# A change to a kernel

A Trainium2 kernel in raw Bass. Each change is traced through the code before it is run; then its result is given, and at the end why.

## The inputs

From the reference program:

~~~python
D_MODEL = 1024
BATCH = 1
SEQ = 512
DEPTH = 2
N_MIXERS = 2
EPS = 1e-6
ATTN_HEADS = 16
ATTN_KV_HEADS = 4
ATTN_HEAD_DIM = D_MODEL // ATTN_HEADS
ATTN_GROUP = ATTN_HEADS // ATTN_KV_HEADS
WINDOW = 128
BLOCK = 128
ROPE_THETA = 500000.0
ROPE_DIM = ATTN_HEAD_DIM // 4
Q_W = ATTN_HEADS * ATTN_HEAD_DIM
KV_W = ATTN_KV_HEADS * ATTN_HEAD_DIM
MEM_LEN = 256
MEM_HEADS = 4
MEM_HEAD_DIM = 128
MEM_W = MEM_HEADS * MEM_HEAD_DIM
LRU_WIDTH = D_MODEL
LRU_BLOCKS = 8
LRU_BLOCK_DIM = LRU_WIDTH // LRU_BLOCKS
LRU_C = 8.0
CONV_WIDTH = 4
CONV_LEFT = (CONV_WIDTH - 1) // 2
ATTN_IN_W = Q_W + 2 * KV_W + MEM_W
LRU_IN_W = 2 * LRU_WIDTH + MEM_W
MIX_OUT_W = Q_W + MEM_W
D_FF = 4 * D_MODEL
NEG = -1e30
GRID_W = 64
WIN_H_MAX = 8
WIN_W = 16
COL_BLOCK = 16
COL_SLAB = 32
NA_HEADS = 8
NA_HEAD_DIM = 64
NA_WIDTH = NA_HEADS * NA_HEAD_DIM
GLA_HEADS = 4
GLA_DK = 64
GLA_DV = 128
GLA_QK_WIDTH = GLA_HEADS * GLA_DK
GLA_V_WIDTH = GLA_HEADS * GLA_DV
GLA_GATE_RANK = 16
GLA_TAU = 16.0
def setup_inputs(seed=0):
    out = dict(first_inputs(seed))
    for name, value in second_inputs(seed + 1).items():
        if name != "x":
            out[name + "_2"] = value
    return out
def setup_inputs(seed=0):
    import zlib
    import numpy as np
    out = dict(_drawn_inputs(seed))
    spreads = {}
    factors = {'mem_norm': 7.019,
     'attn_sinks': 8.0,
     'lru_ba': 36.867,
     'lru_bx': 8.0,
     'ffn1_norm_2': 4.528,
     'na_rpb_2': 3.245,
     'na_gain_2': 16.299,
     'gla_gain_2': 27.004,
     'ffn2_norm_2': 6.389,
     'b_gate_f_2': 2.939,
     'b_gate_b_2': 2.746}
    for name, (base, spread) in spreads.items():
        noise = np.random.default_rng([zlib.crc32(name.encode()), seed]).standard_normal(out[name].shape)
        drawn = base * np.exp(spread * noise) if base else spread * noise
        out[name] = __import__('jax').numpy.asarray(drawn.astype(out[name].dtype))
    for name, factor in factors.items():
        out[name] = (out[name] * factor).astype(out[name].dtype)
    return out
~~~

## The kernel

This version passes the check below. Parts that the changes do not touch are left out, as marked.

~~~python
import itertools
import math
import numpy as np
import concourse.bass as bass
from concourse import mybir
F32 = mybir.dt.float32
F32R = mybir.dt.float32r
I32 = mybir.dt.int32
U8 = mybir.dt.uint8
ALU = mybir.AluOpType
ACT = mybir.ActivationFunctionType
AX_X = mybir.AxisListType.X
P = 128
# ... lines 14 to 22 left out
WIN_HEADS, WIN_KV, WIN_GROUP, WIN_D = 16, 4, 4, 64
# ... lines 24 to 49 left out
    def __init__(self, name, kind, slabs, tiles, blocks, layer=None, group=None, norm=None, next_norm=None, src=None,
                 alpha=None, last=False, tile0=0):
        self.name, self.kind, self.slabs, self.tiles, self.blocks = name, kind, slabs, tiles, blocks
# ... lines 53 to 56 left out
        self.last = last
# ... lines 58 to 89 left out
    at = dict(slab=0, hid=0, swi=0)
    for p in ph:
        p.at = dict(at)
# ... lines 93 to 106 left out
BY_NAME = {_p.name: _p for _p in PHASES}
MEM_SLAB = BY_NAME["memk0"].at["slab"]
# ... lines 109 to 135 left out
def program(nc, a, out):
    def sem(name):
        return nc.alloc_semaphore(name)
    base = 16512
    KB = 1024
    def at(name, shape, dt, off):
        return nc.alloc_sbuf_tensor_at(name, [P] + shape, dt, offset=base + off)
    o_x, o_xg, o_raw, o_spl, o_mem, o_big, o_const = (0, 16 * KB, 48 * KB, 64 * KB, 96 * KB, 112 * KB, 192 * KB)
    x = at("x", [DT, S], F32, o_x)
    xg_hi = at("xg_hi", [DT, S], F32R, o_xg)
    xg_lo = at("xg_lo", [DT, S], F32R, o_xg + 16 * KB)
    w_raw = at("w_raw", [2, SLAB_T * P], F32, o_raw)
    w_hi = at("w_hi", [2, SLAB_T * P], F32R, o_spl)
    w_lo = at("w_lo", [2, SLAB_T * P], F32R, o_spl + 16 * KB)
    eps_ones = at("eps_ones", [P], F32, o_mem)
    mk = [at(f"mk{l}", [MEM_HEADS, MEM], F32, o_mem + 8 * l * KB) for l in range(DEPTH)]
    mv = [at(f"mv{l}", [MEM // P, MEM_HEADS * MEM_D], F32, o_mem + (8 * l + 4) * KB) for l in range(DEPTH)]
    wg_lru = at("wg_lru", [4, 4 * P], F32, o_mem)
    hid_hi = at("hid_hi", [16, S], F32R, o_big)
    hid_lo = at("hid_lo", [16, S], F32R, o_big + 32 * KB)
    mem_raw = at("mem_raw", [DT, MEM], F32, o_big + 56 * KB)
    mem_hi = at("mem_hi", [DT, MEM], F32R, o_big + 48 * KB)
    mem_lo = at("mem_lo", [DT, MEM], F32R, o_big + 72 * KB)
    mem_sq = at("mem_sq", [DT, MEM], F32, o_big + 64 * KB)
    x_sq = at("x_sq", [DT, S], F32, o_big + 64 * KB)
    proj = at("proj", [24, S], F32, o_big)
    mixA_hi = at("mixA_hi", [12, S], F32R, o_big + 32 * KB)
    mixA_lo = at("mixA_lo", [12, S], F32R, o_big + 56 * KB)
    mixL_hi = at("mixL_hi", [DT, S], F32R, o_big)
    mixL_lo = at("mixL_lo", [DT, S], F32R, o_big + 16 * KB)
    mixM_hi = at("mixM_hi", [4, S], F32R, o_big + 32 * KB)
    mixM_lo = at("mixM_lo", [4, S], F32R, o_big + 40 * KB)
    mixN_hi = at("mixN_hi", [4, S], F32R, o_big + 72 * KB)
    mixN_lo = at("mixN_lo", [NCB, 8, P], F32R, o_big + 16 * KB)
    mixG_hi = at("mixG_hi", [4, S], F32R, o_big)
    mixG_lo = at("mixG_lo", [4, S], F32R, o_big + 40 * KB)
    rope_cos = at("rope_cos", [S], F32, o_big + 32 * KB)
    rope_sin = at("rope_sin", [S], F32, o_big + 34 * KB)
    rope_pos = at("rope_pos", [S], I32, o_big + 36 * KB)
    rope_ang = at("rope_ang", [S], F32, o_big + 38 * KB)
    rope_k = at("rope_k", [S], F32, o_big + 40 * KB)
    rope_r = at("rope_r", [2, S], F32, o_big + 42 * KB)
    vtok_w = at("vtok_w", [SB, WIN_KV * WIN_D], F32, o_big + 20 * KB)
    sc = at("sc", [2, 4, 384], F32, o_xg)
    pt = at("pt", [2, 3, BANK], F32, o_xg + 12 * KB)
    sc_first = [at("sc_first0", [4, 256], F32, o_big + 62 * KB), at("sc_first1", [4, 384], F32, o_big + 66 * KB)]
    sc_m = at("sc_m", [2, 2, 256], F32, o_xg)
    pt_m = at("pt_m", [2, 2, 2, P], F32, o_xg + 4 * KB)
    att = at("att", [GLA_HEADS, SB * SB, P], F32, o_big)
    dec = at("dec", [3, 2, 2, S], F32, o_big + 32 * KB)
    gqk = at("gqk", [4, S], F32, o_big + 56 * KB)
    nv = at("nv", [4, S], F32, o_big + 64 * KB)
    nq = at("nq", [4, S], F32, o_big + 72 * KB)
    vtok_g = at("vtok_g", [SB, GLA_HEADS * GLA_DV], F32, o_big + 32 * KB)
    gy = at("gy", [2, 2, S], F32, o_big + 40 * KB)
    gl = at("gl", [2, 2, S], F32, o_big + 48 * KB)
    gfin = at("gfin", [GLA_HEADS, S], F32, o_big + 40 * KB)
    gsq = at("gsq", [GLA_HEADS, S], F32, o_big + 48 * KB)
    vgat = at("vgat", [NCB, 4, 256], F32, o_big)
    o_all = at("o_all", [NCB, BANK], F32, o_big + 8 * KB)
    vtok_n = at("vtok_n", [NCB, 2, BANK], F32, o_big + 16 * KB)
    pt_n = at("pt_n", [2, 2, BANK], F32, o_big + 32 * KB)
    sc_n = at("sc_n", [2, 4, 256], F32, o_big + 48 * KB)
    nk = at("nk", [4, S], F32, o_big + 56 * KB)
    nsq = at("nsq", [S], F32, o_big + 64 * KB)
    rpb = at("rpb", [NA_HEADS, ROWS, BW], F32, o_mem)
    gla_mask = at("gla_mask", [len(LEVELS), P], U8, o_mem + 12 * KB)
    mask_raw = at("mask_raw", [len(LEVELS), P], I32, o_mem)
    ginv = at("ginv", [S], F32, o_mem + 14 * KB)
    code = at("code", [P], F32, o_mem + 14 * KB)
    codew = at("codew", [DT, CODES], F32, o_big + 64 * KB)
    wgate = at("wgate", [2, 256], F32, o_big + 66 * KB)
    gsum = at("gsum", [2, 2, S], F32, -8 * KB)
    xc = at("xc", [3, S], F32, o_big + 64 * KB)
    l_t = at("l_t", [2, 2, S], F32, o_big + 48 * KB)
    l_v = at("l_v", [2, 2, S], F32, o_big + 56 * KB)
    l_e = at("l_e", [2, 2, S], F32, o_big + 70 * KB)
    c = [o_const]
    def const(name, shape, dt=F32):
        size = int(np.prod(shape)) * mybir.dt.size(dt)
        t = at(name, shape, dt, c[0])
        c[0] += (size + 31) // 32 * 32
        return t
    ident = const("ident", [P])
    ones = const("ones", [P])
    vec = const("vec", [NVEC])
    r_bc = const("r_bc", [S])
    l_y = at("l_y", [2, S], F32, c[0])
    gv = at("gv", [4, S], F32, c[0])
    bias_n = at("bias_n", [2, 4, ROWS * SLAB_C], F32, c[0])
    ssq = const("ssq", [S])
# ... lines 227 to 237 left out
    rec = const("rec", [4])
# ... lines 239 to 254 left out
    ps = nc.alloc_psum_tensor("ps", [P, 8, BANK], F32)
# ... lines 256 to 262 left out
    setup = sem("setup")
    hi_done = sem("hi_done")
    lo_done = sem("lo_done")
    mm_done = sem("mm_done")
    evac = sem("evac")
    mv_mm = sem("mv_mm")
    mem_sq_done = sem("mem_sq_done")
    mem_ss = sem("mem_ss")
    mem_rt = sem("mem_rt")
    mem_r = sem("mem_r")
    mem_g = sem("mem_g")
    mem_h = sem("mem_h")
    mem_ready = sem("mem_ready")
    first_hi = sem("first_hi")
    first_lo = sem("first_lo")
    xg_h = sem("xg_h")
    xg_ready = sem("xg_ready")
    sq_done = sem("sq_done")
    ssq_ready = sem("ssq_ready")
    xsq_done = sem("xsq_done")
    mem_add = sem("mem_add")
    end_sq = sem("end_sq")
    end_rt = sem("end_rt")
    end_r = sem("end_r")
    end_bc = sem("end_bc")
    ss_mm = sem("ss_mm")
    ss_rt = sem("ss_rt")
    r_ready = sem("r_ready")
    silu_done = sem("silu_done")
    hval = sem("hval")
    hid_h = sem("hid_h")
    hid_ready = sem("hid_ready")
    s_ready = sem("s_ready")
    s_read = sem("s_read")
    mx_done = sem("mx_done")
    nm_ready = sem("nm_ready")
    sm_ready = sem("sm_ready")
    exp_done = sem("exp_done")
    esink_done = sem("esink_done")
    pt_psum = sem("pt_psum")
    pt_ready = sem("pt_ready")
    o_psum = sem("o_psum")
    den_done = sem("den_done")
    rec_read = sem("rec_read")
    rec_done = sem("rec_done")
    o_ready = sem("o_ready")
    ot_psum = sem("ot_psum")
    ot_hi = sem("ot_hi")
    ot_ready = sem("ot_ready")
    rope_step = sem("rope_step")
    rope_sc = sem("rope_sc")
    rope_in = sem("rope_in")
    rope_t = sem("rope_t")
    rope_u = sem("rope_u")
    rope_done = sem("rope_done")
    vt_psum = sem("vt_psum")
    vt_ready = sem("vt_ready")
    rpb_in = sem("rpb_in")
    b2_in = sem("b2_in")
    mask_ready = sem("mask_ready")
    vg_ready = sem("vg_ready")
    bias_ready = sem("bias_ready")
    nss_done = sem("nss_done")
    nvar_done = sem("nvar_done")
    npow_done = sem("npow_done")
    on_ready = sem("on_ready")
    cw_in = sem("cw_in")
    cw_ready = sem("cw_ready")
    code_mm = sem("code_mm")
    code_ready = sem("code_ready")
    z_mm = sem("z_mm")
    gy_done = sem("gy_done")
    gl_done = sem("gl_done")
    ga_done = sem("ga_done")
    gs_done = sem("gs_done")
    gprep = sem("gprep")
    diff_done = sem("diff_done")
    dec_done = sem("dec_done")
    fac_ready = sem("fac_ready")
    a_psum = sem("a_psum")
    a_read = sem("a_read")
    go_psum = sem("go_psum")
    gsq_done = sem("gsq_done")
    gss_psum = sem("gss_psum")
    grt_done = sem("grt_done")
    gr_done = sem("gr_done")
    gmid_done = sem("gmid_done")
    gr_mm = sem("gr_mm")
    gy_raw = sem("gy_raw")
# ... lines 352 to 396 left out
    Q = 4
# ... lines 398 to 402 left out
    def window_units():
        us = []
        for pair, half, b in itertools.product(range(2), range(2), range(SB)):
            u = Unit()
            kbs = [k for k in (b - 1, b, b + 1) if 0 <= k < SB]
            u.nk, u.d, u.kind, u.wide, u.nh, u.s_bank = len(kbs), WIN_D, "window", True, 4, 0
            k0 = kbs[0] * P
            heads = [(g, 2 * half + i) for g in range(2) for i in range(2)]
            u.q = [proj[g * WIN_D:(g + 1) * WIN_D, pair * 4 + i, b * P:(b + 1) * P] for g, i in heads]
            u.k = [proj[g * WIN_D:(g + 1) * WIN_D, 8 + pair, k0:k0 + u.nk * P] for g, i in heads]
            u.mask = win_mask[:, (kbs[0] - b + 1) * P:(kbs[0] - b + 1 + u.nk) * P]\
                .unsqueeze(1).to_broadcast([P, 2, u.nk * P])
            u.scale = WIN_D ** -0.5
            u.v = [[vtok_w[:, kb, (2 * pair + g) * WIN_D:(2 * pair + g + 1) * WIN_D] for g in range(2)] for kb in kbs]
            u.sink = (2 * pair + half) * 4
            u.pt_bank, u.o_bank, u.o_col, u.ot_bank, u.ot_col = 4, 7, 0, 7, 256
# ... lines 419 to 424 left out
    def memory_units(l):
# ... lines 426 to 428 left out
        for b, h0 in itertools.product(range(SB), range(0, MEM_HEADS, nh)):
# ... lines 430 to 435 left out
            u.s_bank, u.pt_bank, u.o_bank, u.ot_bank = ((0, 4, 2, 3), (4, 5, 6, 6))[l]
            u.wide, u.o_col, u.ot_col = False, 0, 256 * l
# ... lines 438 to 442 left out
    def near_units(l):
        us = []
        for half in range(2):
            for j in range(NCB):
# ... lines 447 to 461 left out
                u.pt_bank, u.o_bank, u.ot_bank = 2, 4, 5
                u.wide, u.o_col, u.ot_col = False, 0, 0
# ... lines 464 to 468 left out
    SECTIONS = {"window": window_units() + memory_units(0), "mem1": memory_units(1),
                "near0": near_units(0), "near1": near_units(1)}
    un = fin = 0
    for name, us in SECTIONS.items():
# ... lines 473 to 514 left out
    NVT["window"], NVT["gla0"], NVT["near0"], NVT["gla1"], NVT["near1"] = 0, 2, 2 + 2, 2 + 6, 2 + 8
# ... lines 516 to 527 left out
    M1 = SECTIONS["mem1"]
# ... lines 529 to 536 left out
    def _(sp):
# ... lines 538 to 544 left out
        sp.dma_start(ident[:], a["ident"]).then_inc(const_in, 16)
        sp.dma_start(na_mask[:], a["na_mask"]).then_inc(const_in, 16)
        for p in PHASES:
            w = p.tiles * P
            if p.name == "in1_1":
                sp.wait_ge(o_psum, SECTIONS["window"][-1].n + 1)
                sp.dma_start(wg_lru[:], a["gates"][:, 0:4].rearrange("p n w -> p n w")).then_inc(wg_in[0], 16)
                for j in range(p.slabs):
                    s = MIX_IN + j
                    sp.wait_ge(lo_done, s - 1)
                    sp.dma_start(w_raw[:, s % 2, :], a["in1_1"][j]).then_inc(slab_in[s % 2], 16)
                    if 5 <= j < 9:
                        sp.wait_ge(g_mm, j - 4)
                        sp.dma_start(wg_lru[:, j - 5, :], a["gates"][:, j - 1]).then_inc(wg_in[j - 4], 16)
                continue
            with sp.Fori(1 if p.name == "in1_0" else 0, p.slabs // 2) as i:
                for q in range(2):
                    sp.wait_ge(lo_done, 2 * i + (p.at["slab"] + q - 1))
                    sp.dma_start(w_raw[:, q, 0:w], a[p.name][bass.ds(2 * i + q, 1)].rearrange("s p w -> (s p) w"))\
                        .then_inc(slab_in[q], 16)
        for m in range(DT):
            sp.wait_ge(out_done, m + 1)
            sp.dma_start(out[m], x[:, m, :]).then_inc(out_st, 16)
        sp.wait_ge(out_st, 16 * DT)
    @blk.gpsimd
    def _(pool):
        pool.memset(neg_half[:], -0.5).then_inc(half_set, 1)
        pool.wait_ge(evac, EV0 + Q)
        pool.wait_ge(mem_in, 16)
        pool.tensor_tensor(mem_sq[:], mem_raw[:], mem_raw[:], ALU.mult).then_inc(mem_add, 1)
        for step, half in enumerate((4, 2, 1)):
            pool.wait_ge(mem_add, step + 1)
            pool.tensor_tensor(mem_sq[:, 0:half, :], mem_sq[:, 0:half, :], mem_sq[:, half:2 * half, :], ALU.add)\
                .then_inc(mem_sq_done if half == 1 else mem_add, 1)
        def rope_halves(n):
            if n == 0:
                pool.wait_ge(rope_sc, 1)
            else:
                pool.wait_ge(rope_t, 2 * n)
            pool.wait_ge(evac, EV0 + Q * (n + 2))
            t0 = ROPE_TILES[2 * n]
            for lane in (0, WIN_D):
                for to, src in ((lane, lane + 8), (lane + 8, lane)):
                    pool.dma_start(rope_r[to:to + 8, :, :], proj[src:src + 8, t0:t0 + 2, :]).then_inc(rope_in, 16)
        for n in range(len(ROPE_TILES) // 2):
            rope_halves(n)
        def tile(m):
            return x[:, bass.ds(m, 1), :].rearrange("p a s -> p (a s)")
        def sq_base(n):
            return (DT - 1) * (n - 1) - 4 * (n > gained(MIX_NEXT))
        def squares(n, wait, own=DT):
            pool.wait_ge(ss_mm, n)
            wait(0)
            pool.tensor_tensor(ssq[:], x[:, 0, :], x[:, 0, :], ALU.mult).then_inc(ssq_ready, 1)
            with pool.Fori(1, own) as m:
                wait(m)
                pool.wait_ge(ssq_ready, m + DT * n)
                pool.tensor_tensor(sq[:], tile(m), tile(m), ALU.mult).then_inc(sq_done, 1)
                pool.wait_ge(sq_done, m + sq_base(n))
                pool.tensor_tensor(ssq[:], ssq[:], sq[:], ALU.add).then_inc(ssq_ready, 1)
        def two_squares(n, wait):
            pool.wait_ge(vec_in, 16)
            pool.wait_ge(ss_mm, n)
            step = 1
            for m in range(DT):
                wait(m)
                if m == 0:
                    pool.memset(eps_ones[:], EPS).then_inc(mid_step, 1)
                t = mid_sq if m else ssq[:]
                if m:
                    pool.wait_ge(ssq_ready, m + DT * n)
                pool.tensor_scalar(t, x[:, m, :], v("norm", DT * MID + m), 1.0, ALU.mult, ALU.mult).then_inc(mid_step, 1)
                step += 1
                pool.wait_ge(mid_step, step)
                if m:
                    pool.tensor_tensor(t, t, t, ALU.mult).then_inc(mid_step, 1)
                    step += 1
                    pool.wait_ge(mid_step, step)
                    pool.tensor_tensor(ssq[:], ssq[:], t, ALU.add).then_inc(ssq_ready, 1)
                else:
                    pool.tensor_tensor(t, t, t, ALU.mult).then_inc(ssq_ready, 1)
                if m:
                    pool.wait_ge(mid_ss_ready, m)
                    pool.tensor_tensor(sq[:], x[:, m, :], x[:, m, :], ALU.mult).then_inc(sq_done, 1)
                    pool.wait_ge(sq_done, m + sq_base(n))
                    pool.tensor_tensor(mid_ss, mid_ss, sq[:], ALU.add).then_inc(mid_ss_ready, 1)
                else:
                    pool.tensor_tensor(mid_ss, x[:, m, :], x[:, m, :], ALU.mult).then_inc(mid_ss_ready, 1)
        def load_tables(p, l):
            wait_all_dense(pool, p.at["slab"])
# ... lines 635 to 649 left out
        def exponents(l):
            pool.wait_ge(gs_done, l + 1)
            for s, H in enumerate(STEPS):
                if s == 0:
                    continue
                if s >= 3:
                    pool.wait_ge(a_psum, 2 * NPROD * l + 2 * (LAST_OF[s - 3] + 1))
                for part in range(2):
                    to = dec[:, s % 3, part].rearrange("p f s -> p (f s)").rearrange("p (n u h) -> p n u h", u=2, h=H)
                    for u in range(2):
                        d = 1 - (part + u) % 2
                        sums = gsum[:, d].rearrange("p f s -> p (f s)")
                        half = sums.rearrange("p (n u h) -> p n u h", u=2, h=H)[:, :, u, :]
                        m = H - 1 + d
                        mid = sums.rearrange("p (n h) -> p n h", h=2 * H)[:, :, m:m + 1].to_broadcast([P, S // H, H])
                        last = pool.tensor_tensor(to[:, :, u, :], (half, mid)[1 - u], (mid, half)[1 - u],
                                                  ALU.subtract)
                last.then_inc(diff_done, 1)
        def near(l):
            us = SECTIONS[f"near{l}"]
            pool.wait_ge(rpb_in, 16 * ROWS * (l + 1))
            pool.wait_ge(const_in, 32)
            def bias(u):
                off = NA_OFF[u.j] + 16
                var = {0: 0, -16: 2}.get(NA_OFF[u.j], 1)
                if u.m < 2:
                    pool.wait_ge(vt_psum, NVT[f"gla{l}"] + 2)
                else:
                    pool.wait_ge(s_read, us[u.m - 2].n + 1)
                pool.tensor_tensor(bias_n[:, u.m % 2].rearrange("p h (r c) -> p (h r) c", c=SLAB_C),
                                   rpb[:, 4 * u.half:4 * u.half + 4, :, off:off + SLAB_C]
                                   .rearrange("p h r c -> p (h r) c"),
                                   na_mask[:, var, :].unsqueeze(1).to_broadcast([P, 4 * ROWS, SLAB_C]),
                                   ALU.add).then_inc(bias_ready, 1)
            bias(us[0])
            bias(us[1])
            pool.wait_ge(evac, EV0 + Q * (GATED_AT[l] + 4))
            pool.wait_ge(go_psum, 2 * (l + 1))
            for j in range(NCB):
                c0 = j * CB + NA_OFF[j]
                for t in range(4):
                    last = pool.tensor_copy(vgat[:, j, t, :].rearrange("p (r c) -> p r c", c=SLAB_C),
                                            nv[:, t, :].rearrange("p (r c) -> p r c", c=COLS)
                                            [:, :, c0:c0 + SLAB_C])
                last.then_inc(vg_ready, 1)
            for u in us[2:]:
                bias(u)
            for j in range(NCB):
                inv_root(NCB * l + j)
        for p in PHASES:
            if p.name == "out1_1":
                n = gained(MIX_NEXT)
                squares(n, lambda m: pool.wait_ge(evac, 3 * m + half_out(0, 0)), 4)
                for b in range(4):
                    pool.wait_ge(half_sq, b + 1)
                    pool.wait_ge(ssq_ready, 4 + b + DT * n)
                    pool.tensor_tensor(ssq[:], ssq[:], tmp[:, b % 2, :], ALU.add).then_inc(ssq_ready, 1)
            if p.kind == "gated":
                exponents(p.layer - 2)
                near(p.layer - 2)
            if p.name in ("up2_0_0_0", "up2_1_0_0"):
                load_tables(p, int(p.name[4]))
            if p.kind == "resid" and p.last:
                e = Q // p.blocks
                n, wait = gained(p.next_norm), lambda m: pool.wait_ge(evac, e * m + (EV0 + Q * p.at["slab"] + e))
                if p.name in ("out2_0", "out2_1"):
                    wait = lambda m: pool.wait_ge(evac, m + (EV0 + Q * (p.at["slab"] + 2) + 1))
                if p.next_norm == MID + 1:
                    two_squares(n, wait)
                else:
                    squares(n, wait, DT - 1 if p.next_norm == NORMS - 1 else DT)
    TERMS = ((0, 0), (0, 1), (1, 0))
    @blk.tensor
    def _(pe):
        def token_rms(n):
            pe.wait_ge(ssq_ready, DT * (n + 1))
            if n:
                pe.wait_ge(ss_rt, n)
            if n == 0:
                pe.matmul(ps[:, 7, :], ones[:], x_sq[:, 0, :], start=True, stop=True).then_inc(ss_mm, 1)
            elif n == gained(MID + 1):
                pe.wait_ge(mid_ss_ready, DT)
                pe.matmul(ps[:, 6, :], ones[:], mid_ss, start=True, stop=True).then_inc(mid_mm, 1)
                pe.matmul(ps[:, 7, :], ones[:], ssq[:], start=True, stop=False)
                pe.matmul(ps[:, 7, :], eps_ones[:], mid_ss, start=False, stop=True).then_inc(ss_mm, 1)
            else:
                pe.matmul(ps[:, 7, :], ones[:], ssq[:], start=True, stop=True).then_inc(ss_mm, 1)
        def memory_sums():
            pe.wait_ge(mem_sq_done, 1)
            pe.matmul(ps[:, 6, 0:MEM], ones[:], mem_sq[:, 0, :], start=True, stop=True).then_inc(mem_ss, 1)
        def last_rms():
            pe.wait_ge(ssq_ready, DT * (gained(NORMS - 1) + 1) - 1)
            for part, src in enumerate((ssq[:], tmp[:, 0, :])):
# ... lines 743 to 749 left out
            for b in range(SB):
                last = pe.transpose(ps[:, 0, b * P:(b + 1) * P], rec[:, b:b + 1].to_broadcast([P, P]), ident[:])
            last.then_inc(end_bc, 1)
        def product(p, src, ready=None, base_ready=0, rms=None):
            s0 = p.at["slab"]
            def slab(i, q, between=None):
# ... lines 756 to 759 left out
                for b, k in order:
# ... lines 761 to 768 left out
                    if k == p.ktiles - 1:
                        last.then_inc(mm_done, Q // p.blocks)
# ... lines 771 to 789 left out
        def first_out(q, k0, k1):
            s = MEM_SLAB + MEM_SLABS + q
            if k0 == 0:
                pe.wait_ge(lo_done, s + 1)
                if q == 0:
                    pe.wait_ge(evac, EV0 + Q * s)
                    pe.wait_ge(ot_ready, SECTIONS["window"][15].f + 1)
# ... lines 797 to 801 left out
            if k1 == 12:
                last.then_inc(mm_done, Q)
        def gated_out(l, m):
# ... lines 805 to 818 left out
            last.then_inc(mm_done, 1)
        def near_out(p):
            l, s0 = p.layer - 2, p.at["slab"] + 2
            by_row = dict(j=NCB, r=ROWS)
            pe.wait_ge(ot_ready, SECTIONS[f"near{l}"][-1].f + 1)
            for m in range(DT):
# ... lines 825 to 837 left out
                last.then_inc(mm_done, 1)
        def memory_slab(n):
            s, l, part = MEM_SLAB + n, n // 4, n % 4
            pe.wait_ge(evac, EV0 + Q * s)
            if part < 2:
# ... lines 843 to 851 left out
                last.then_inc(mm_done, Q)
                return
            m = part - 2
            pe.wait_ge(lo_done, MEM_SLAB + 4 * l + 4)
            for q in range(2):
                for k in range(4):
                    kk = 4 * q + k
                    for n_, (wp, xp) in enumerate(TERMS):
                        last = pe.matmul(ps[:, 6, :], (mem_hi, mem_lo)[xp][:, kk, m * P:(m + 1) * P],
                                         (w_hi, w_lo)[wp][:, q, k * BANK:(k + 1) * BANK],
                                         start=(kk == 0 and n_ == 0), stop=(kk == 7 and n_ == 2))
                if m:
                    last.then_inc(mm_done, Q)
            if not m:
                last.then_inc(mv_mm, 1)
        def scores(u):
            if u.n:
                pe.wait_ge(s_read, u.n)
            if u.kind == "memory" and u.layer == 0:
                pe.wait_ge(evac, EV0 + Q * (MEM_SLAB + 4))
            if u.n == 8:
                pe.wait_ge(rope_done, 10)
            for i, (bank, col, off, n) in score_order(u):
                o, keys = ps[:, bank, col:col + n], u.k[i]
                if u.kind == "near":
                    o = o.rearrange("p (r c) -> p r c", c=SLAB_C)
                else:
                    keys = keys[:, off:off + n]
                last = pe.matmul(o, u.q[i], keys, start=True, stop=True)
            last.then_inc(s_ready, 1)
        def turn_probs(u):
            pe.wait_ge(exp_done, u.n + 1)
            if u.kind == "window" and u.nk == 3:
                pe.wait_ge(evac, EV0 + Q * (MEM_SLAB + sum(m < u.n for m in MEM_UNITS)))
            if u.n:
                pe.wait_ge(pt_ready, u.n)
            for kb in range(u.nk):
                for i in range(u.nh):
                    last = pe.transpose(turned_ps(u)[:, kb, i * P:(i + 1) * P],
                                        score_sb(u)[:, i, kb * P:(kb + 1) * P], ident[:])
            last.then_inc(pt_psum, 1)
        def weigh(u):
            pe.wait_ge(pt_ready, u.n + 1)
            if u.n:
                pe.wait_ge(o_ready, u.n)
            for i in range(u.nh):
                for kb in range(u.nk):
                    last = pe.matmul(ps[:, u.o_bank, u.o_col + i * u.d:u.o_col + (i + 1) * u.d],
                                     turned(u)[:, kb, i * P:(i + 1) * P], u.v[kb][i], start=(kb == 0), stop=(kb == u.nk - 1))
            last.then_inc(o_psum, 1)
        def weigh_window(u):
# ... lines 903 to 913 stand in the diff
                for g in range(2):
                    last = pe.matmul(ps[g * WIN_D:(g + 1) * WIN_D, u.o_bank, u.o_col:u.o_col + 2 * P], u.v[kb][g],
                                     turned(u)[:, kb, 2 * g * P:2 * (g + 1) * P], start=(kb == 0), stop=(kb == u.nk - 1))
            last.then_inc(o_psum, 1)
        def turn_out(u):
            if u.kind == "near":
                pe.wait_ge(on_ready, u.nf + 1)
            else:
                pe.wait_ge(o_ready, u.n + 1)
            if u.f:
                pe.wait_ge(ot_ready, u.f)
            for t in range(u.ntile):
                last = pe.transpose(ps[:, u.ot_bank, u.ot_col + t * P:u.ot_col + (t + 1) * P],
                                    out_row(u)[:, t * P:(t + 1) * P], ident[:])
            last.then_inc(ot_psum, 1)
        def attention(us):
            for u in us[:2]:
                if us is not SECTIONS["window"]:
                    scores(u)
            for n, u in enumerate(us):
                turn_probs(u)
                if n + 2 < len(us):
                    scores(us[n + 2])
                if n in OUT_FILL and n + 2 >= len(us):
                    first_out(*OUT_FILL[n])
                if n and us[n - 1].kind == "memory":
                    turn_out(us[n - 1])
                if n in MEM_UNITS:
                    memory_slab(MEM_UNITS.index(n))
                if u.kind == "window":
                    weigh_window(u)
                else:
                    weigh(u)
                if n in OUT_FILL and n + 2 < len(us):
                    first_out(*OUT_FILL[n])
            first_out(1, 4, 6)
            turn_out(us[-1])
            first_out(1, 6, 8)
            pe.wait_ge(ot_ready, us[-1].f + 1)
        def half_slab(s, b, bank, ready=None):
            for k in range(DT):
                if ready is not None:
# ... lines 956 to 961 left out
            last.then_inc(mm_done, Q // 2)
        def gated(p):
            l, s0 = p.layer - 2, p.at["slab"]
            us = SECTIONS[f"near{l}"]
# ... lines 966 to 1008 left out
            def turn_gated():
                pe.wait_ge(evac, EV0 + Q * (s0 + 6))
                for half in range(2):
                    pe.wait_ge(a_read, places + 2 * (NPROD - 2) + half)
                    for b in range(2):
                        for h in range(4):
                            last = pe.transpose(ps[:, (4, 0)[half] + b, h * P:(h + 1) * P],
                                                gv[:, h, (2 * half + b) * P:(2 * half + b + 1) * P], ident[:])
# ... lines 1017 to 1041 left out
            def turn_values(j):
# ... lines 1043 to 1047 left out
                for kb in range(2):
                    for t in range(4):
                        last = pe.transpose(ps[:, (2, 4)[j % 2] + kb, t * P:(t + 1) * P],
                                            vgat[:, j, t, kb * P:(kb + 1) * P], ident[:])
# ... lines 1052 to 1113 left out
        def first_projection(p):
            us = SECTIONS["window"]
            def values():
                pe.wait_ge(const_in, 32)
                pe.wait_ge(evac, EV0 + Q)
                for n in range(2):
                    for i in range(4):
                        b = 2 * n + i // 2
                        last = pe.transpose(ps[:, 4 + n, i * P:(i + 1) * P],
                                            proj[:, 10 + i % 2, b * P:(b + 1) * P], ident[:])
                    last.then_inc(vt_psum, 1)
            for j in range(p.slabs):
# ... lines 1126 to 1134 left out
                for b in range(2):
# ... lines 1136 to 1145 left out
                    last.then_inc(mm_done, Q // 2)
# ... lines 1147 to 1159 left out
        def mixer():
            def dense(j, between=None):
# ... lines 1162 to 1164 left out
                for b in range(2):
# ... lines 1166 to 1173 left out
                    last.then_inc(mm_done, Q // 2)
# ... lines 1175 to 1187 left out
            def out(h, part, b, k0=0, k1=4):
# ... lines 1189 to 1202 left out
                if k1 == 4:
                    last.then_inc(mm_done, 1)
# ... lines 1205 to 1256 left out
        for p in PHASES:
# ... lines 1258 to 1260 left out
            elif p.name == "in1_0":
                first_projection(p)
                attention(SECTIONS["window"])
# ... lines 1264 to 1280 left out
    def _(act):
        def split_high(s, q, w, i=0, stride=0):
            act.wait_ge(slab_in[q], 16 * (s // 2 + 1) + 8 * stride * i)
            if not (isinstance(i, int) and s < 2):
                act.wait_ge(mm_done, Q * (s - 1) + Q * stride * i)
# ... lines 1286 to 1288 left out
        def each_slab(p, epilogue, first=0, after=None):
            s0, n2 = p.at["slab"], p.slabs // 2
            w = max(p.tiles, p.next_tiles) * P
            def body(i, split):
                for q in range(2):
                    ahead = p.name == "out1_0" and isinstance(i, int) and i == q == 0
                    if ahead:
                        act.wait_ge(slab_in[0], 16 * (s0 // 2 + 2))
                        act.wait_ge(mm_done, Q * (s0 + 1))
# ... lines 1298 to 1316 left out
        def epilogue(p):
# ... lines 1318 to 1338 left out
            def proj_done(i, q):
                if p.name == "in1_0" and 2 * i + q == p.slabs - 1:
                    exponentials(SECTIONS["window"][0], 0)
# ... lines 1342 to 1354 left out
        def first_tables(slab):
# ... lines 1356 to 1363 left out
            if slab == 1:
                values([vtok_w[:, 2 * n:2 * n + 2, :].rearrange("p b d -> p (b d)") for n in range(2)],
                       NVT["window"])
# ... lines 1367 to 1369 left out
        def exponentials(u, n):
            s_ = score_sb(u)
            act.wait_ge(nm_ready, u.n + 1)
            if n >= 2:
                act.wait_ge(rec_done, u.n - 1)
# ... lines 1375 to 1378 left out
            if u.kind == "window":
# ... lines 1380 to 1386 left out
        def attention(us):
            if us is not SECTIONS["window"]:
                exponentials(us[0], 0)
            for n, u in enumerate(us):
                alone = u.kind == "window" and n not in MEM_UNITS
# ... lines 1392 to 1397 left out
                if us is SECTIONS["window"] and n in MEM_AHEAD:
                    split = MEM_SLAB + MEM_AHEAD[n]
                    split_high(split, split % 2, SLAB_T * P)
                if u.kind == "window":
# ... lines 1402 to 1406 left out
                    act.activation(tmp[:, 1, 0:2 * P], ps[:, u.ot_bank, u.ot_col:u.ot_col + 2 * P], ACT.Copy)\
                        .then_inc(rec_read, 1)
                if us is SECTIONS["window"] and n in MEM_SPLITS:
                    split = MEM_SLAB + MEM_SPLITS[n]
# ... lines 1411 to 1513 left out
        def gated(p):
            l, s0 = p.layer - 2, p.at["slab"]
            us = SECTIONS[f"near{l}"]
# ... lines 1517 to 1529 left out
            def middles():
                act.wait_ge(gs_done, l + 1)
                for u in range(2):
                    for d in range(2):
                        act.activation(gmid[:, u, d, :].unsqueeze(2), gsum[:, d, :, 255 + d:256 + d], ACT.Copy,
# ... lines 1535 to 1641 left out
        for n, p in enumerate(PHASES):
# ... lines 1643 to 1662 left out
            if p.name == "in1_0":
                attention(SECTIONS["window"])
# ... lines 1665 to 1668 left out
        act.activation(den[:].unsqueeze(2), ps[:, 4:8, 0:1], ACT.Sqrt, bias=eps_c[:], scale=1.0 / D).then_inc(end_rt, 1)
    @blk.vector
    def _(dve):
# ... lines 1672 to 1697 left out
        def epilogue(p):
            s0 = p.at["slab"]
            def block_done(i, q, b):
                dve.wait_ge(mm_done, 2 * Q * i + (Q * (s0 + q) + Q // p.blocks * (b + 1)))
            def read(i, q, b):
                dve.wait_ge(evac, 2 * Q * i + (EV0 + Q * (s0 + q) + Q // p.blocks * (b + 1)))
            def first_scaled(i, q):
                j, us = 2 * i + q, SECTIONS["window"]
# ... lines 1706 to 1807 left out
        def memory_slab(n):
            s, l, part = MEM_SLAB + n, n // 4, n % 4
            if part == 2:
                dve.wait_ge(mv_mm, l + 1)
            else:
                dve.wait_ge(mm_done, Q * (s + 1))
            if part < 2:
                dve.tensor_copy(mk[l][:, 2 * part:2 * part + 2, :].rearrange("p h k -> p (h k)"), ps[:, 6, :])\
                    .then_inc(evac, Q)
            else:
                dve.tensor_copy(mv[l][:, part - 2, :], ps[:, 6, :]).then_inc(evac, Q)
        def front(u, n):
            dve.wait_ge(s_ready, u.n + 1)
            if n >= 2:
                dve.wait_ge(pt_psum, u.n - 1)
            s_ = score_sb(u)
            if u.kind == "near":
                dve.wait_ge(bias_ready, u.bias)
            if u.wide:
                for g in range(2):
                    last = dve.scalar_tensor_tensor(out=s_[:, 2 * g:2 * g + 2, :], in0=score_ps(u)[:, g], scalar=u.scale,
                                                    in1=u.mask, op0=ALU.mult, op1=ALU.add)
            elif u.mask is not None:
                last = dve.scalar_tensor_tensor(out=s_, in0=score_ps(u), scalar=u.scale, in1=u.mask, op0=ALU.mult,
                                                op1=ALU.add)
            else:
                last = dve.tensor_scalar(s_, score_ps(u), u.scale, None, ALU.mult)
            last.then_inc(s_read, 1)
            dve.wait_ge(s_read, u.n + 1)
            dve.tensor_reduce(mx[:, 0:u.nh], s_, AX_X, ALU.max).then_inc(mx_done, 1)
            dve.wait_ge(mx_done, u.n + 1)
            if n >= 2:
                dve.wait_ge(exp_done, u.n - 1)
                if u.kind == "window":
                    dve.wait_ge(esink_done, u.n - 1)
            if u.kind == "window":
                sinks = nsink[:, u.sink:u.sink + 4]
                dve.scalar_tensor_tensor(out=nmx[:, u.n % 2, :], in0=mx[:], scalar=-1.0, in1=sinks, op0=ALU.mult,
                                         op1=ALU.min).then_inc(nm_ready, 1)
                dve.wait_ge(nm_ready, u.n + 1)
                dve.tensor_tensor(smx[:, u.n % 2, :], nmx[:, u.n % 2, :], sinks, ALU.subtract)\
                    .then_inc(sm_ready, 1)
            else:
                dve.tensor_scalar(nmx[:, u.n % 2, 0:u.nh], mx[:, 0:u.nh], -1.0, None, ALU.mult).then_inc(nm_ready, 1)
        def inverse_window(u):
            dve.wait_ge(exp_done, u.n + 1)
            dve.wait_ge(esink_done, u.n + 1)
            dve.tensor_tensor(den[:], rowsum[:, u.n % 2, :], esink[:, u.n % 2, :], ALU.add).then_inc(den_done, 1)
            dve.wait_ge(den_done, u.n + 1)
            dve.reciprocal(rec[:], den[:]).then_inc(rec_done, 1)
        def finish_window(u):
            dve.wait_ge(rec_read, u.n + 1)
            dve.wait_ge(o_psum, u.n + 1)
            o = tmp[:, 0, 0:2 * P]
            dve.tensor_tensor(o, ps[:, u.o_bank, u.o_col:u.o_col + 2 * P], tmp[:, 1, 0:2 * P], ALU.mult).then_inc(o_ready, 1)
            dve.wait_ge(o_ready, u.n + 1)
            o = o.rearrange("p (t q) -> p t q", t=2)
            dve.tensor_copy(u.hi, o).then_inc(ot_hi, 1)
            dve.wait_ge(ot_hi, u.f + 1)
            dve.tensor_tensor(u.lo, o, u.hi.bitcast(F32), ALU.subtract).then_inc(ot_ready, 1)
        def back(u):
            dve.wait_ge(exp_done, u.n + 1)
            dve.reciprocal(rec[:, 0:u.nh], rowsum[:, u.n % 2, 0:u.nh]).then_inc(rec_done, 1)
            dve.wait_ge(rec_done, u.n + 1)
            dve.wait_ge(o_psum, u.n + 1)
            dve.tensor_tensor(out_sb(u).rearrange("p (h d) -> p h d", h=u.nh),
                              ps[:, u.o_bank, u.o_col:u.o_col + u.nh * u.d].rearrange("p (h d) -> p h d", h=u.nh),
                              rec[:, 0:u.nh].unsqueeze(2).to_broadcast([P, u.nh, u.d]), ALU.mult).then_inc(o_ready, 1)
        def near_var(u):
            dve.wait_ge(nss_done, u.nf + 1)
            dve.tensor_scalar(nvar[:], nss[:], 1.0 / (NA_HEADS * NA_D), EPS, ALU.mult, ALU.add).then_inc(nvar_done, 1)
        def near_scale(u):
            dve.wait_ge(npow_done, u.nf + 1)
            dve.wait_ge(o_ready, u.n + 1)
            dve.tensor_scalar(out_row(u), out_row(u), npow[:], None, ALU.mult).then_inc(on_ready, 1)
        def finish(u, between=None):
            dve.wait_ge(ot_psum, u.f + 1)
            src = ps[:, u.ot_bank, u.ot_col:u.ot_col + u.ntile * P]
            if u.kind == "near":
                parts = [(src[:, t * P:(t + 1) * P], u.hi[t], u.lo[t],
                          v("na_gain", 4 * (u.nf // NCB) + t)) for t in range(4)]
                for s_, hi, lo, g in parts:
                    last = dve.tensor_scalar(hi, s_, g, None, ALU.mult)
                last.then_inc(ot_hi, 1)
                if between is not None:
                    between()
                dve.wait_ge(ot_hi, u.f + 1)
                for s_, hi, lo, g in parts:
                    last = dve.scalar_tensor_tensor(out=lo, in0=s_, scalar=g, in1=hi.bitcast(F32), op0=ALU.mult,
                                                    op1=ALU.subtract)
                last.then_inc(ot_ready, 1)
            else:
                s_ = src.rearrange("p (t q) -> p t q", t=u.ntile)
# ... lines 1901 to 1903 left out
        def attention(us):
            for n, u in enumerate(us[:2]):
                if us is not SECTIONS["window"]:
                    front(u, n)
            if us is SECTIONS["window"]:
                inverse_window(us[0])
            for n, u in enumerate(us):
                if n + 2 < len(us):
                    front(us[n + 2], n + 2)
                if us is SECTIONS["window"] and n == 0:
                    rope(8)
                    rope(9)
                if us is SECTIONS["window"] and n in MEM_AHEAD:
                    split = MEM_SLAB + MEM_AHEAD[n]
                    split_low(split, split % 2, SLAB_T * P)
                if us is SECTIONS["window"] and n in MEM_UNITS:
                    memory_slab(MEM_UNITS.index(n))
                if u.kind == "window":
                    finish_window(u)
                    if us[n + 1].kind == "window":
                        inverse_window(us[n + 1])
                else:
                    back(u)
                    if n and us[n - 1].kind != "window" and us[n - 1].last:
                        finish(us[n - 1])
                if us is SECTIONS["window"] and n in MEM_SPLITS:
                    split = MEM_SLAB + MEM_SPLITS[n]
# ... lines 1931 to 1991 left out
        def mixer():
# ... lines 1993 to 1999 left out
            def read(s, bank, tile):
                for b in range(2):
                    dve.wait_ge(mm_done, Q * s + Q // 2 * (b + 1))
# ... lines 2003 to 2019 left out
            def inputs(n):
# ... lines 2021 to 2023 left out
                dve.scalar_tensor_tensor(out=vv, in0=vv, scalar=1.0,
                                         in1=xc[:, n % 3, :].unsqueeze(1).to_broadcast([P, 2, S]),
# ... lines 2026 to 2062 left out
            def add(h, b):
                dve.wait_ge(mm_done, Q * (MIX_O + 3 * h + 2) + b + 1)
# ... lines 2065 to 2153 left out
        def gated(p):
            l, s0 = p.layer - 2, p.at["slab"]
            us = SECTIONS[f"near{l}"]
            shape = dict(j=NCB, c=CB)
            places = 2 * NPROD * l
            def evict(t):
                dve.wait_ge(mm_done, Q * s0 + Q // 2 * (t + 1))
# ... lines 2161 to 2181 left out
            def place(j):
                s, d = PRODUCTS[j]
                for half in range(2):
# ... lines 2185 to 2199 left out
                    else:
                        m = gla_mask[:, LEVELS.index(STEPS[s]), :].unsqueeze(1).to_broadcast([P, SB, P])
# ... lines 2202 to 2221 left out
            def add(m):
                dve.wait_ge(mm_done, Q * OUT2_AT[l] + m + 1)
# ... lines 2224 to 2308 left out
        def near_out(p):
# ... lines 2310 to 2315 left out
            for m in range(DT):
                dve.wait_ge(mm_done, Q * s0 + m + 1)
# ... lines 2318 to 2332 left out
        for g, (name, d) in enumerate((("ba", 0), ("bx", 0), ("ba", 1), ("bx", 1))):
            dve.tensor_scalar(hb[:].rearrange("p (n g) -> p n g", g=4)[:, :, g:g + 1], v(name, DT * d, DT).unsqueeze(2),
# ... lines 2335 to 2358 left out
        for p in PHASES:
# ... lines 2360 to 2380 left out
            if p.name == "in1_0":
                each_slab(p, epilogue(p), p.slabs // 2, first_tables)
                attention(SECTIONS["window"])
# ... lines 2384 to 2388 left out
            if p.kind == "swiglu" and p.name in ("up2_0_0_0", "up2_1_0_0"):
# ... lines 2390 to 2392 left out
                dve.tensor_tensor(codew[:], codew[:], gain.unsqueeze(2).to_broadcast([P, DT, CODES]), ALU.mult)\
                    .then_inc(cw_ready, 1)
        dve.wait_ge(end_rt, 1)
        dve.reciprocal(rec[:], den[:]).then_inc(end_r, 1)
# ... lines 2397 to 2409 left out
def layout(i):
# ... lines 2411 to 2438 left out
    lane = np.arange(P) % WIN_D
    put("inv_freq", np.where(lane < 8, -freq[lane % 8], np.where(lane < 16, freq[lane % 8], 0)).astype(np.float32)[:, None])
    a["vecs"] = cols
    a["ident"] = np.eye(P, dtype=np.float32)
# ... lines 2443 to 2472 left out
    wq = w[:, :1024].reshape(D, WIN_HEADS, WIN_D)[:, heads].reshape(D, 1024)
# ... lines 2474 to 2479 left out
    for l in range(DEPTH):
        if l == 0:
            wo = f["w_out"][0]
            pairs = wo[:1024].reshape(WIN_HEADS, WIN_D, D)[heads].reshape(1024, D)
# ... lines 2484 to 2516 left out
~~~

## The check

Each version is built for the chip and then run in the instruction-level simulator with its race detector on. The run must end, and the outputs must be finite and agree with the reference within bounds. A version can fail by a data race, a semaphore race, a deadlock, NaN or inf, wrong values, a read of memory that it has not written, or a refusal by the build. The simulator fills memory that was never written with NaN and refuses most reads of bytes that still belong to an earlier tile.

## Change 1, to the kernel above

~~~diff
--- before.py
+++ after.py
@@ -903,11 +903,10 @@
             pe.wait_ge(rec_done, u.n + 1)
             if u.n:
                 pe.wait_ge(o_ready, u.n)
+            by_tile = rec[:].rearrange("p (g i) -> p i g", i=2)
             for i in range(2):
-                for g in range(2):
-                    h = 2 * g + i
-                    last = pe.matmul(ps[g * WIN_D:(g + 1) * WIN_D, u.ot_bank, u.ot_col + i * P:u.ot_col + (i + 1) * P],
-                                     rec[:, h:h + 1].to_broadcast([P, WIN_D]), ident[:], start=True, stop=True)
+                last = pe.transpose(ps[:, u.ot_bank, u.ot_col + i * P:u.ot_col + (i + 1) * P],
+                                    by_tile[:, i, :].unsqueeze(2).to_broadcast([P, 2, WIN_D]), ident[:])
             last.then_inc(ot_psum, 1)
             pe.wait_ge(pt_ready, u.n + 1)
             for kb in range(u.nk):
~~~

### Trace

1. The diff has one hunk, in `weigh_window`.
   - It adds the view `by_tile`, which is `rec[:]` regrouped from `p (g i)` to `p i g`.
   - It replaces four matmuls (i, g in 0..1) into `ps[g*64:(g+1)*64, ot_bank, ...]` with two `pe.transpose` calls over all 128 partitions.
   - It touches `rec`, `ident`, PSUM bank 7 columns 256..511, and `ot_psum`, whose increment still stands on `last`.

2. Old values. For i=0, g=1, h = 2, the stationary operand is `rec[:, 2:3]` repeated 64 times and the moving operand is `ident`. So out[64+d, n] = rec[n, 2]. In general, out[64g+d, i*128+n] = rec[n, 2g+i].

3. New values. `rec` is `const("rec", [4])`, shape [128, 4]. With i=2, g is also 2, and by_tile[p, i, g] = rec[p, 2g+i]. `by_tile[:, i, :]` is [128, 2] with step 2, `unsqueeze(2)` gives [128, 2, 1], and the broadcast gives [128, 2, 64]. Flattened, column m = 64g+d.
   - i=0: m=0..63 read rec 0, m=64..127 read rec 2.
   - i=1: m=0..63 read rec 1, m=64..127 read rec 3.
   - The transpose gives out[m, n] = in[n, m] = rec[n, 2g+i], which is the old map exactly.

4. Does the head order match the consumer? `u.q` lists heads as (g, i), and the product into `o` takes `turned(u)[:, kb, 2*g*P:2*(g+1)*P]` into partitions 64g.., columns i*128+n. `finish_window` multiplies o by `tmp[:, 1, 0:2*P]`, copied from the same column order. Factor rec[n, 2g+i] meets head 2g+i in both versions.

5. Is the operand legal? Dim 0 steps one row over 128 partitions. Later dims are [2, 2] and [0, 64], all inside the 4-element row. The Trainium skill's SBUF page describes an operand as a start address plus step/count pairs for up to four dimensions, so this layout is encodable. A zero-step transpose input already appears in `last_rms`: `rec[:, b:b+1].to_broadcast([P, P])`. What remains is whether the builder's transpose accepts a three-dimensional input against a 2-D output. The free size is 2*64 = 128, equal to the output's partitions. No printed line shows a 3-D transpose input, so that residue stays open, with no printed sign of a refusal.

6. Output rules: F32 data, F32 identity and F32 PSUM, 128 columns at 256 or 384, 512 bytes each. They end at column 512, inside bank 7. The 1- or 2-byte pairing rule for transposes does not apply to four-byte elements.

7. Could the wider write clear bits of an open accumulation? The old four matmuls carried `start=True` and covered all four quadrants of bank 7 too. `o` shares the bank at `o_col` 0, but its matmuls come later in the function, and each opens with `start=(kb == 0)`. The previous unit's o group stopped at its last kb. For nk=2 or nk=3, g=0 and g=1 use different quadrants. No group spans the transposes. If a transpose sets or clears bits, the next o start resets them before kb=1 accumulates.

8. Is `rec` stable? The retained `pe.wait_ge(rec_done, u.n + 1)` precedes the reads. For u.n=0 it waits for 1, from `inverse_window(us[0])`. The next write by DVE to `rec` follows `finish_window(u)`, which waits `rec_read` at u.n+1. ACT's wait before that copy lies in lines left out. The hunk leaves it alone.

9. Is overwriting the old bank contents ordered? For u.n=1, `pe.wait_ge(o_ready, u.n)` needs 1. That increment sits on the DVE multiply which reads o and comes after `rec_read` 1. So both the ACT and DVE reads of bank 7 are complete. A middle unit n=8 waits for 8, and the last window unit follows the same form.

10. Semaphore count: `last` is now transpose i=1 and increments `ot_psum` once per unit, as before. TensorE matmuls complete in program order, so the i=0 write has landed when i=1 signals. No wait was removed.

11. Neighbours on PE: before the two transposes stand the waits, and after them `pe.wait_ge(pt_ready, u.n + 1)` and the o products. The o products write columns 0..255 and do not overlap 256..511. Whether ACT's read of bank 7 can meet those writes depends on its hidden waits, but the o writes are the same, and their earliest point is gated by `pt_ready` as before. The new pair only changes how the earlier signal is produced.

12. Numerics: a permuted copy of finite reciprocals is at least as exact as a product with the identity.

13. Weighing: values, counts and ordering all match. The riskiest new access is the [128, 2, 64] transpose input, whose size and partition step fit and whose bytes are ordered by `pe.wait_ge(rec_done, u.n + 1)`. The forecast is a pass, with a build refusal of the 3-D operand as the main remaining risk.

Verdict before the run: it passes the check (chance of passing: 85 in 100).

### Result

The version was refused by the build.

~~~text
AssertionError: matmul: the stationary operand (lhsT) lowers to [[4, 128], [2, 2], [0, 64]], which must be a [K, M] pattern with exactly one free dimension (got 3 dims including the partition dim); slice or rearrange lhsT so its free dims merge (the compiler back end: "RHS AP can only have one free dimension")
  line 722, in program: @blk.tensor
  line 1262, in _: attention(SECTIONS["window"])
  line 943, in attention: weigh_window(u)
  line 908, in weigh_window: last = pe.transpose(ps[:, u.ot_bank, u.ot_col + i * P:u.ot_col + (i + 1) * P],
~~~

## Trying a fix

The build refuses the stationary operand of the new `pe.transpose`: it lowers to `[[4, 128], [2, 2], [0, 64]]`. `by_tile[:, i, :]` takes two entries of `rec` two apart, and the broadcast repeats each 64 times. Steps 2 and 0 cannot merge into the one free dimension that lhsT may have. Step 5 left this question open. The `to_broadcast([P, P])` in `last_rms` has a single step of 0 and is sound. Keeping two full transposes needs each 128-column row stored contiguously. DVE can write it in `inverse_window`, whose output patterns may have two free dimensions. The window's `sc` and `pt` end 24 KB into the 32 KB at `o_xg`, so 1 KB at 30 KB serves once the first projection's matmuls have read `xg_lo`.

~~~diff
--- before.py
+++ after.py
@@ -178,4 +178,5 @@
     vtok_w = at("vtok_w", [SB, WIN_KV * WIN_D], F32, o_big + 20 * KB)
     sc = at("sc", [2, 4, 384], F32, o_xg)
+    rec_w = at("rec_w", [2, P], F32, o_xg + 30 * KB)
     pt = at("pt", [2, 3, BANK], F32, o_xg + 12 * KB)
     sc_first = [at("sc_first0", [4, 256], F32, o_big + 62 * KB), at("sc_first1", [4, 384], F32, o_big + 66 * KB)]
@@ -904,8 +905,7 @@
             if u.n:
                 pe.wait_ge(o_ready, u.n)
-            by_tile = rec[:].rearrange("p (g i) -> p i g", i=2)
             for i in range(2):
                 last = pe.transpose(ps[:, u.ot_bank, u.ot_col + i * P:u.ot_col + (i + 1) * P],
-                                    by_tile[:, i, :].unsqueeze(2).to_broadcast([P, 2, WIN_D]), ident[:])
+                                    rec_w[:, i, :], ident[:])
             last.then_inc(ot_psum, 1)
             pe.wait_ge(pt_ready, u.n + 1)
@@ -1854,5 +1854,10 @@
             dve.tensor_tensor(den[:], rowsum[:, u.n % 2, :], esink[:, u.n % 2, :], ALU.add).then_inc(den_done, 1)
             dve.wait_ge(den_done, u.n + 1)
-            dve.reciprocal(rec[:], den[:]).then_inc(rec_done, 1)
+            dve.wait_ge(mm_done, Q * MEM_SLAB)
+            by_tile = den[:].rearrange("p (g i) -> p i g", i=2)
+            for i in range(2):
+                last = dve.reciprocal(rec_w[:, i, :].rearrange("p (g d) -> p g d", g=2),
+                                      by_tile[:, i, :].unsqueeze(2).to_broadcast([P, 2, WIN_D]))
+            last.then_inc(rec_done, 1)
         def finish_window(u):
             dve.wait_ge(rec_read, u.n + 1)
~~~

Each stationary operand becomes 128 contiguous columns, and column 64g+d holds the reciprocal for head 2g+i. `rec_done` still rises once per unit, on the second reciprocal, and the next unit's write still follows `rec_read`. The wait for `Q * MEM_SLAB` orders the first write after the projection's reads of `xg_lo`, and PE reaches that count before attention. The main risk is a left-out buffer that also uses the tail of `o_xg`; a pass is likely. Chance of passing: 84 in 100.

The patched version passed the check.

The run confirms the build accepts the contiguous operand and the patch cures the fault for the check; it was not run on a chip. Both transposes over 128 partitions stay. They did not need contiguous rows, as the text before the patch has it: the message asks for one free dimension, and a row need not be contiguous for that, as the step of 0 in `last_rms` shows. The price is 1 KB of SBUF in each partition, one more DVE wait, and two `dve.reciprocal` calls over 128 columns each per window unit in place of one over four. That the tail of `o_xg` is free rests partly on left-out lines; the race detector found no conflict. That `Q * MEM_SLAB` covers all the projection's reads of `xg_lo` also rests on left-out lines, since neither those matmuls nor the list of phases is printed. The wait for `Q * MEM_SLAB` was not tested alone.

## Why change 1 failed

The deciding rule comes from the message: a stationary operand is a [K, M] pattern with exactly one free dimension, and the data operand of `pe.transpose` takes that place. Two free dims of more than one element each merge only if the outer step equals inner step times inner count. Here that product is 0 * 64 = 0, and the outer step is 2. The removed operand, `rec[:, h:h + 1].to_broadcast([P, WIN_D])`, had a single free dimension and so met the rule.

On a chip. The build refuses this version, so no program exists and nothing reaches a chip.

The trace in hindsight. Step 5 went wrong. It derived the right pattern, then judged it "encodable" from the general four-dimension layout of an operand. It set beside it `rec[:, b:b+1].to_broadcast([P, P])`, which has one free dimension and so supports nothing about two. It asked whether a three-dimensional input is accepted, but not whether the two free dims merge. It checked the total of 128 columns instead of the pattern.

Slices such as `proj[:, 10 + i % 2, b * P:(b + 1) * P]` and `turned(u)[:, kb, i * P:(i + 1) * P]` were printed evidence of the one-dimension form. Step 5 left a residue open and step 13 named it as the main risk, yet the forecast stayed at a pass. Step 13's "whose size and partition step fit" was true and did not bear on the rule. The value map of steps 2 to 4 stands: the patched version lays out the same values and passes.

To carry over. When a change hands a broadcast or regrouped view to a matmul or transpose as the stationary operand, write out its [step, count] pairs and check that the free dims merge into one; a matching element total is not enough.
